# A change to a kernel

A Trainium2 kernel in raw Bass. Each change is traced through the code before it is run; then its result is given, and at the end why.

## The inputs

From the reference program:

~~~python
D_MODEL = 1024
BATCH = 1
SEQ = 512
DEPTH = 2
GRID_W = 64
CTX_LEN = 256
N_EVEN = (DEPTH + 1) // 2
N_ODD = DEPTH // 2
EPS = 1e-6
NA_HEADS = 8
NA_DH = 64
NA_W = NA_HEADS * NA_DH
NA_WIN_R = 8
NA_WIN_C = 16
DN_HEADS = 4
DN_DK = 128
DN_DV = 128
DN_QK_W = DN_HEADS * DN_DK
DN_W = DN_HEADS * DN_DV
DN_CONV_W = 2 * DN_QK_W + DN_W
DN_CONV = 5
DN_CHUNK = 64
MIX0_W = NA_W + DN_W
OFF_DN = 3 * NA_W
OFF_AB = OFF_DN + DN_CONV_W
OFF_Z = OFF_AB + 4 * DN_HEADS
IN0_W = OFF_Z + MIX0_W
HY_W = D_MODEL
HY_ORDER = 2
HY_DIRS = 2
HY_CONV = 3
HY_EMB = 33
HY_BANDS = (HY_EMB - 1) // 2
HY_FFN = 64
HY_TARGET = 1e-2
HY_DECAY_MIN = math.log(HY_TARGET) / 1.5
HY_DECAY_MAX = math.log(HY_TARGET) / 0.3
IN1_W = (HY_ORDER + 1) * HY_W + HY_W
N_MIXERS = 2
NORM_EPS = 1e-6
N_HEADS = 16
N_KV_HEADS = 4
HEAD_DIM = D_MODEL // N_HEADS
KV_GROUP = N_HEADS // N_KV_HEADS
Q_BLOCK = 128
ROPE_THETA = 10000.0
ROPE_PAIRS = HEAD_DIM // 4
RWKV_HEAD = 64
RWKV_HEADS = D_MODEL // RWKV_HEAD
def setup_inputs(seed=0):
    out = dict(first_inputs(seed))
    for name, value in second_inputs(seed + 1).items():
        if name != "x":
            out[name + "_2"] = value
    return out
def setup_inputs(seed=0):
    import zlib
    import numpy as np
    out = dict(_drawn_inputs(seed))
    spreads = {}
    factors = {'rwkv_k_k_2': 4.462, 'rwkv_ln_g_2': 4.603, 'rwkv_ln_b_2': 4.345}
    for name, (base, spread) in spreads.items():
        noise = np.random.default_rng([zlib.crc32(name.encode()), seed]).standard_normal(out[name].shape)
        drawn = base * np.exp(spread * noise) if base else spread * noise
        out[name] = jnp.asarray(drawn.astype(out[name].dtype))
    for name, factor in factors.items():
        out[name] = (out[name] * factor).astype(out[name].dtype)
    return out
~~~

## The kernel

This version passes the check below. Parts that the changes do not touch are left out, as marked.

~~~python
import math
from contextlib import ExitStack
import numpy as np
import concourse.bass as bass
from concourse import mybir
F32 = mybir.dt.float32
ALU = mybir.AluOpType
ACT = mybir.ActivationFunctionType
AX = mybir.AxisListType
ADD, SUB, MUL, MAX, MIN = ALU.add, ALU.subtract, ALU.mult, ALU.max, ALU.min
D = 1024
KT = 8
NX = 512
NC = 256
NT = NX + NC
RNG = ((0, NX), (NX, NC))
# ... lines 17 to 24 left out
    def up(self, *key, by=1):
        self.n += by
        self.count[key] = self.n
        if self.owner is not None:
            self.owner.last = (self.sem, self.n)
        return self.sem, by
    def at(self, *key):
        return self.sem, self.count.get(key, 0)
class Quiet:
    def then_inc(self, *_):
        return self
    def wait_ge(self, *_):
        return self
    def matmul(self, *_, **k):
        return self
    def transpose(self, *_, **k):
        return self
    def activation(self, *_, **k):
        return self
    def tensor_tensor(self, *_, **k):
        return self
    def tensor_scalar(self, *_, **k):
        return self
    def scalar_tensor_tensor(self, *_, **k):
        return self
    def tensor_copy(self, *_, **k):
        return self
# ... lines 52 to 57 left out
    def reciprocal(self, *_, **k):
        return self
# ... lines 60 to 66 left out
    def wait_ge(self, sem, value):
        assert value > 0 or isinstance(self.h, Quiet), (self.name, sem)
        if self.seen.get(id(sem), 0) < value:
            self.h.wait_ge(sem, value)
            self.seen[id(sem)] = value
class Core:
    def __init__(self, nc, es, ins):
        self.nc, self.es, self.ins = nc, es, ins
        self.mem = es.enter_context(nc.sbuf_tensor("mem", [128, MEM], F32))
        ps = es.enter_context(nc.psum_tensor("ps", [128, 8, 512], F32))
        self.ps = [ps[:, i, :] for i in range(8)]
# ... lines 78 to 105 left out
    def take(self, view):
        return self.ring.take(view)
    def spent(self, n, sig, *key):
        self.ring.spent(n, sig, *key)
# ... lines 110 to 118 left out
        at, out = MEM - sum(sizes), []
# ... lines 120 to 123 left out
class Ring:
    def __init__(self, K, name, slots, tag=0):
        self.tag = tag
        self.K, self.name, self.slots, self.fetched, self.taken, self.spent_at = K, name, slots, 0, 0, {}
# ... lines 128 to 142 left out
    def take(self, view):
        n = self.taken
        self.taken += 1
        self.K.pe.wait_ge(*self.landed(n).at(self.tag, n))
        return n, view(self.slots[self.slot(n)])
    def spent(self, n, sig, *key):
        self.spent_at[n] = [(sig, key)]
def kn(n):
    return lambda b: b[:, 0:KT * n].rearrange("p (k n) -> p k n", n=n)
def wsrc(w, c, n):
    return w[:, c:c + n].rearrange("(k p) n -> p k n", p=128)
def group(e, out, pairs, n=None):
    n = n or len(pairs)
    for i, (l, r) in enumerate(pairs):
        ins = e.h.matmul(out, l, r, start=(i == 0), stop=(i == n - 1))
    return ins
# ... lines 159 to 168 left out
    for _ in weave(*streams):
# ... lines 170 to 214 left out
    P = np.zeros((128, 128))
# ... lines 216 to 229 left out
def C(K, n, j=None, w=128):
    o, n_ = CN[n]
    return K.cn[:, o:o + n_] if j is None else K.cn[:, o + j * w:o + (j + 1) * w]
def PVC(K, n, j=0, w=1):
    o, _ = PV[n]
    return K.pvt[:, o + j:o + j + w]
EPS6, EPS128, EPS64, EPSGN, ONE = range(5)
def E_(K, i):
    o, _ = CN["eps"]
    return K.cn[:, o + i:o + i + 1]
def vacant(K, b):
    for sig, key in K.busy.get(b, ()):
        K.pe.wait_ge(*sig.at(*key))
# ... lines 243 to 251 stand in the diff
                b = banks[i % len(banks)]
                vacant(K, b)
                group(pe, K.ps[b][:, 0:rn], ((s[:, k, j * 128:(j + 1) * 128], act(k, r0, rn)) for k in range(KT)), KT).then_inc(*lin.up(tag, i))
                K.busy[b] = [(ev, (tag, i))]
                i += 1
                if beside:
                    next(beside, None)
        K.spent(n, lin, tag, i - 1)
def linear_sp(K, w, cols, beside=None, tiles=2, skip=0):
    for c, m, n in slabs(cols)[skip:]:
        K.fetch(kn(n * 128), wsrc(w, c, n * 128))
        for _ in range(tiles if beside else 0):
            next(beside, None)
def linear_tiles(K, cols, ranges, banks):
    out = []
    for m in range(cols[1] // 128):
        for ri, (r0, rn) in enumerate(ranges):
# ... lines 269 to 271 left out
ALL = tuple(range(8))
def setup(K):
    K.busy = {}
    K.cn = K.alloc(_cnn)
    K.pvt = K.alloc(_pvn)
    K.xall = K.alloc(KT * NT)
    K.xt = K.xall[:, 0:KT * NX].rearrange("p (k n) -> p k n", n=NX)
    K.xc = K.xall[:, KT * NX:KT * NT].rearrange("p (k n) -> p k n", n=NC)
    rows = K.alloc(1024)
    K.rows, K.rowmem = [rows[:, 0:512], rows[:, 512:1024]], rows[:, 0:512]
    K.csmem, K.spare = K.alloc(512), K.alloc(1)
    K.cs = {n: K.csmem[:, j * 256:j * 256 + 256].rearrange("p (a b) -> p a b", b=32) for j, n in enumerate(("c", "c2"))}
    K.mv = {n: K.a3(nt, 2) for n, (_, nt, _) in MODS.items()}
# ... lines 285 to 291 left out
    def act():
        for n in ("c", "c2"):
            K.act.wait_ge(*zero.at(n))
            K.act.h.activation(K.cs[n][:, :, 0:2], PVC(K, n, 0, 16).rearrange("p (a b) -> p a b", b=2), ACT.Silu).then_inc(*gate.up(n))
# ... lines 296 to 304 left out
def mod_stream(K, banks, bq, jobs, ring=None):
# ... lines 306 to 352 left out
        for i, _ in plan:
# ... lines 354 to 365 left out
def scales(K, name, i_sh, i_sc, g, o=None):
# ... lines 367 to 375 left out
    def __init__(self, K, tag, src, ranges, ready, sq, acc, rs, banks, gain=None):
        self.K, self.tag, self.src, self.ready, self.sq, self.acc, self.rsb, self.banks = K, tag, src, ready, sq, acc, rs, banks
        self.R, self.gain = list(enumerate(ranges)), gain
        self.sqs, self.rs, self.out = K.sig("nrm_sq", "act"), K.sig("nrm_rs", "act"), K.sig("nrm_out", "act")
# ... lines 380 to 395 left out
        K, tag, sqs, pl, part = self.K, self.tag, self.sqs, self.pl, self.part
# ... lines 397 to 409 left out
        K, tag, sqs, sm, pl, part = self.K, self.tag, self.sqs, self.sm, self.pl, self.part
# ... lines 411 to 428 left out
        K, tag = self.K, self.tag
        K.act.h.activation(q, ss, ACT.Ln, bias=E_(K, EPS6), scale=1.0 / D).then_inc(*self.rs.up(tag, *name, 0))
        K.act.wait_ge(*self.rs.at(tag, *name, 0))
        K.act.h.activation(q, q, ACT.Exp, scale=-0.5).then_inc(*self.rs.up(tag, *name, 1))
    def chain(self):
        K, tag, V, ml, q, r = self.K, self.tag, self.K.dve, self.ml, self.gain[3], self.rsb
# ... lines 435 to 445 left out
        r0, rn = self.R[ri][1]
        return self.rsb[:, r0:r0 + rn]
    def apply(self, dst, post, late=()):
        return apply_norm(self.K, self.tag, self.src, dst, [x for _, x in self.R], self.factors, post, late)
# ... lines 450 to 453 left out
    for ri, (r0, rn) in enumerate(ranges):
# ... lines 455 to 469 left out
def residual(K, tag, name, gi, cols, ranges, banks, beside=None, ready=None):
    lin, ev = K.sig("lin", "pe"), K.sig("res", "dve")
    K.dve.wait_ge(*modulated(K, name, gi))
    for i, m, ri, r0, rn, p in linear_tiles(K, cols, ranges, banks):
# ... lines 474 to 478 left out
        K.dve.h.scalar_tensor_tensor(out=x, in0=p, scalar=K.mv[name][:, gi * 8 + m, ri:ri + 1], in1=x, op0=MUL, op1=ADD).then_inc(*ev.up(tag, i))
# ... lines 480 to 487 left out
    S = [m[:, i * 768:i * 768 + 768] for i in range(4)]
    return {"all": m, "S": [S[0:2], S[2:4]], "pt": [m[:, 3072:4608], m[:, 4608:6144]],
            "st": [[K.alloc(2) for _ in range(2)] for _ in range(4)]}
def attend(K, tag, pairs, R, ready, bias_in=None):
# ... lines 492 to 494 left out
    mx, rc, pd = (K.sig(f"at_{x}", "dve") for x in ("max", "recip", "copy"))
# ... lines 496 to 500 left out
    before = [sum(groups(j) for j in range(i)) for i in range(n)]
# ... lines 502 to 573 left out
        V = K.dve
# ... lines 575 to 599 left out
    def act():
        A = K.act
        for i in range(n + 2):
            if i < n:
                P = of(i)
                for o in range(2):
                    A.wait_ge(*mx.at(tag, i, o))
                    if i >= 2:
                        A.wait_ge(*tr.at(tag, i - 2, groups(i - 2) - 1))
                    A.h.activation(weights(i, o), weights(i, o) if P.bias else scores(i, o), ACT.Exp, bias=stat(i, o, 0), scale=-1.0 if P.bias else 1.0, accum_out=stat(i, o, 1)).then_inc(*ex.up(tag, i, o))
            if 0 <= i - 2 and jobs[i - 2][1] == of(i - 2).nqt - 1:
                p = jobs[i - 2][0]
                A.wait_ge(*vl.at(tag, i - 2))
                for j, (dst, src) in enumerate(pairs[p].out(K.ps[6])):
                    ins = A.h.activation(dst, src, ACT.Copy)
                ins.then_inc(*ov.up(tag, p))
            if 0 <= i - 1 < n:
                for g in range(groups(i - 1) - 1):
                    dst, src = unload(A, i - 1, g)
                    A.h.activation(dst, src, ACT.Copy).then_inc(*pa.up(tag, i - 1, g))
            yield
# ... lines 621 to 632 left out
def even(K):
    I = K.ins
    mark0 = K.top
    K.id64 = K.alloc(64)
# ... lines 637 to 641 left out
    A, B = scaled(K, "e_mod_b", 0, o)
    loaded = lambda ri, k: (K.sig("ld_ctx" if ri else "ld_x"), (0,))
    mem = ot.rearrange("p k n -> p (k n)")
# ... lines 645 to 648 left out
    for _ in range(3):
# ... lines 650 to 659 left out
    K.top = mark1
    deltanet(K, ht, hap, ot)
    K.fence()
    K.top = mark1
    n = even_out(K, hap, ot)
    K.fence()
    K.top = mark0
    return n
def neighbourhood(K, ht, hap, ot):
    I, W = K.ins, K.ins["e_w_in"]
# ... lines 670 to 675 left out
    lin, ea, ev = K.sig("lin", "pe"), K.sig("qk_copy", "act"), K.sig("v_copy", "dve")
    ldm, ldb, bad = K.sig("ld_mask"), [K.sig("ld_bias0"), K.sig("ld_bias1")], K.sig("bias_mask", "pool")
    mx = K.sig("at_max", "dve")
# ... lines 679 to 695 left out
        for i, m, ri, r0, rn, p in linear_tiles(K, (0, 512), RNG[:1], ALL):
# ... lines 697 to 699 left out
        for i, m, ri, r0, rn, p in linear_tiles(K, (512, 512), RNG, ALL):
# ... lines 701 to 725 left out
        dst = by_col(ot[:, p, :])
# ... lines 727 to 772 left out
    I, W = K.ins, K.ins["e_w_in"]
    qT, kT = K.a3(4, NX), K.a3(4, NT)
    kt, vt = K.a3(6, 512), K.a3(6, 512)
    G, BE, AB, T1, T2 = K.a3(6, 8), K.a3(6, 8), K.a3(6, 16), K.a3(6, 8), K.a3(6, 8)
# ... lines 777 to 782 left out
    K.top = mark2
# ... lines 784 to 790 left out
    rs = [K.alloc(NT) for _ in range(2)]
    zero, lin, ones, tr = K.sig("dn_pad0", "pool"), K.sig("lin", "pe"), K.sig("dn_ones", "pe"), K.sig("dn_turn", "pe")
# ... lines 793 to 797 left out
    banks = (0, 1, 2, 3)
# ... lines 799 to 818 left out
        for ri, (r0, rn) in enumerate(ranges(j)):
# ... lines 820 to 913 left out
        K.busy[4] = [(dv, ("ab",))]
# ... lines 915 to 921 left out
    def act():
        K.act.wait_ge(*dv.at("t1"))
        K.act.h.activation(BE, AB[:, :, 8:16], ACT.Sigmoid).then_inc(*va.up("be"))
        K.act.h.activation(T2, T1, ACT.Abs).then_inc(*va.up("abs"))
        K.act.wait_ge(*va.at("abs"))
        K.act.h.activation(T2, T2, ACT.Exp, scale=-1.0).then_inc(*va.up("exp"))
        K.act.wait_ge(*va.at("exp"))
        K.act.h.activation(T2, T2, ACT.Ln, bias=E_(K, ONE)).then_inc(*va.up("ln"))
        K.act.h.activation(ea, PVC(K, "a_log", 0, 8), ACT.Exp).then_inc(*va.up("ea"))
        for d in range(2):
            K.act.wait_ge(*dv.at("e2", d))
            K.act.h.activation(EGC[:, d], GC[:, d], ACT.Exp).then_inc(*va.up("egc", d))
            K.act.h.activation(EGL[:, d], GL[:, d], ACT.Exp).then_inc(*va.up("egl", d))
            K.act.h.activation(E2[:, d], E2[:, d], ACT.Exp).then_inc(*va.up("e2", d))
    def dve():
        V = K.dve
# ... lines 938 to 950 left out
        V.h.tensor_scalar(G, T1, -1.0, None, MUL).then_inc(*dv.up("G"))
# ... lines 952 to 964 left out
    held = K.ring.slots[K.ring.slot(first + 2)]
# ... lines 966 to 972 left out
    S = K.rows
# ... lines 974 to 995 left out
        K.busy[a] = [(ux, (d, i, "x"))] + ([(ex, (d, i, "qs"))] if x else [])
# ... lines 997 to 1000 left out
        K.busy[b] = [(ux, (d, i, "L"))]
# ... lines 1002 to 1012 left out
        s, q, U, T, P = 1 - d, d, RI[d]["U"], RI[d]["T"], RI[d]["P"]
# ... lines 1014 to 1016 left out
        K.busy[c] = [(inv.cp, (inv.key, "T", 6))]
# ... lines 1018 to 1024 left out
        K.busy[a] = [(inv.cp, (inv.key, "P", 6))]
# ... lines 1026 to 1052 left out
        kk = p[3 * d + 1]
        for e in range(2):
            K.dve.h.tensor_tensor(m3(Lc[d])[on(e)], part(kk, e, e), part(em[d], e, e), MUL).then_inc(*ux.up(d, i, "L", e))
        K.dve.h.tensor_tensor(m3(Lo[d])[on(s)], part(kk, s, q), part(em[d], s, q), MUL).then_inc(*ux.up(d, i, "L"))
# ... lines 1057 to 1072 left out
        dst = part(ub[d][i % 2], q, s).rearrange("p (g h) w -> p h g w", h=2)
        src = K.two(3 * d)[on(q), :, 0:128].rearrange("p h (g w) -> p h g w", w=64)
# ... lines 1075 to 1088 left out
        K.act.h.activation(em[d], em[d], ACT.Exp, scale=-1.0).then_inc(*ex.up(d, i, "em"))
# ... lines 1090 to 1119 left out
        K.pool.h.tensor_tensor(m3(Lc[d]), m3(Lc[d]), strength(d, tt, slice(0, 128), 128), MUL).then_inc(*scl.up(d, i, "L"))
# ... lines 1121 to 1273 left out
    def act():
        for sig, key in K.od_done:
            K.act.wait_ge(*sig.at(*key))
        for h in range(4):
            K.act.h.activation(gm[h], ot[:, 4 + h, :], ACT.Square).then_inc(*sq.up(h, 0))
        for h in range(4):
            K.act.wait_ge(*sm.at(h))
            K.act.h.activation(gm[h], K.ps[h], ACT.Ln, bias=E_(K, EPS6), scale=1.0 / 128).then_inc(*sq.up(h, 1))
            K.act.wait_ge(*sq.at(h, 1))
            K.act.h.activation(gm[h], gm[h], ACT.Exp, scale=-0.5).then_inc(*sq.up(h, 2))
# ... lines 1284 to 1291 left out
def gate_and_out(K, tag, wz, zcols, wo, src, sil, mod, mods=None, banks=ALL, m0=0, ready=None):
    zs, zm, lin = K.sig("z_silu", "act"), K.sig("z_mul", "dve"), K.sig("lin", "pe")
# ... lines 1294 to 1301 left out
    def act():
        for i, m, ri, r0, rn, p in linear_tiles(K, zcols, RNG[:1], banks):
            K.act.wait_ge(*lin.at(tag + "z", i))
            if i >= 2:
                K.act.wait_ge(*zm.at(tag, m0 + i - 2))
            K.act.h.activation(sil[i % 2], p, ACT.Silu).then_inc(*zs.up(tag + "z", i))
# ... lines 1308 to 1349 left out
def hyena_consts():
# ... lines 1351 to 1353 left out
    fold = np.stack([np.cos(th) + np.sin(th), np.cos(th) - np.sin(th)])
    unfold = np.transpose(fold, (0, 2, 1)) / 1024
    t = np.concatenate([np.arange(0, 512, 2), np.arange(1, 512, 2)])
    ph = np.pi * np.outer(t, low + 0.5) / 512
    filt = np.stack([np.cos(ph), np.sin(ph)])
    tiles = lambda a: np.transpose(a.reshape(2, -1, 128, a.shape[2]), (2, 0, 1, 3))
# ... lines 1360 to 1363 left out
    feats = np.concatenate([tl[:, None], np.cos(fw), -np.sin(fw)], axis=1).T
# ... lines 1365 to 1382 left out
def hyena(K, norm):
# ... lines 1384 to 1386 left out
    F, Fi, Fh = m4(2, 512), m4(4, 256), m4(4, 256)
    xs = K.xall[:, KT * NX:KT * NT]
    w1, w2, h2 = K.alloc(64), K.alloc(64), K.alloc(512)
    ht = K.a3(KT, NX)
# ... lines 1391 to 1397 stand in the diff
    sn, sa, ff = K.sig("hy_sine", "dve"), K.sig("hy_sin", "act"), K.sig("hy_ffn", "pe")
    sc1 = lambda n: PVC(K, n)[0:64, :]
    def ffn_pe():
        for l, (w, x) in enumerate(((w1[0:33, :], fe[0:33, :]), (w2[0:64, :], h1[0:64, :]))):
            vacant(K, l)
            for s in lw:
# ... lines 1404 to 1408 left out
    def ffn_dve():
        for l, (dst, tmp, f, b) in enumerate(((h1, yo[:, 4, :], "f1", "b1"), (h2, yo[:, 5, :], "f2", "b2"))):
            K.dve.wait_ge(*ff.at(l))
            sine_dve(K, l, dst[0:64, :], K.ps[l][0:64, :], sc1(f), sc1(b), tmp[0:64, :])
# ... lines 1413 to 1427 left out
    s0, s1, acc, rs, g0, g1, gacc, grs, c0, c1, cacc, crs = K.tail(*(512,) * 8, *(256,) * 4)
# ... lines 1429 to 1437 left out
def long_convolutions(K, ht, yo, F, Fi, Fh, h2, xs, sq, hap, lf):
    I, wi = K.ins, K.ins["o_w_in"]
    G, Y = K.a3(8, 512), K.a3(8, 512)
# ... lines 1441 to 1444 left out
    fold = [K.alloc(512) for _ in range(2)]
    half = [K.alloc(256) for _ in range(2)]
    odd = lambda f: f in (1, 2)
# ... lines 1448 to 1452 left out
    w3, ss, lin, gm, tu, fw, iv = (K.sig(n, "pe") for n in ("hy_w3", "hy_ss", "lin", "hy_G", "hy_turn", "hy_fwd", "hy_inv"))
    fl, cv, gc, ml, mx = (K.sig(n, "dve") for n in ("hy_filt", "hy_conv", "hy_Gc", "hy_mul", "hy_mix"))
    sqr, pd, ut, go, dc = (K.sig(n, "act") for n in ("hy_sq", "hy_pad", "hy_UT", "hy_Go", "hy_half"))
    hs, ad, fo = K.sig("hy_sum", "pool"), K.sig("hy_add", "pool"), K.sig("hy_fold", "pool")
    rounds = [(hf * 2 + o, hf, o) for hf in range(2) for o in range(2)]
    tiles = {}
# ... lines 1459 to 1469 left out
    def conv_pe(it, hf, o, ts):
        for t in ts:
            c = order[it, t]
            b = 4 + c % 2
            if t[1] % 2 == 0:
                cur[0:2] = K.take(kn(256))
            n, s = cur
            vacant(K, b)
            group(K.pe, K.ps[b], ((s[:, k, (t[1] % 2) * 128:(t[1] % 2) * 128 + 128], hap(k, 0, NX)) for k in range(KT)), KT).then_inc(*lin.up("hc", c))
            K.busy[b] = [(pd, (c,))]
            if t[1] % 2:
                K.spent(n, lin, "hc", c)
# ... lines 1482 to 1489 left out
    def conv_dve(it, hf, o, ts):
        for t in ts:
            c, V = order[it, t], K.dve
            dst = u[:, t[1], :] if t[0] == "u" else xx[t[1] % 2]
# ... lines 1494 to 1525 left out
    def pe():
        for it, hf, o in rounds:
# ... lines 1528 to 1548 left out
            for g in range(4):
                c, fs = g // 2, slice(g % 2 * 128, g % 2 * 128 + 128)
                for h in range(2):
# ... lines 1552 to 1559 left out
                    ins = group(K.pe, K.ps[b], [(Fh[:, c, tt, fs], (H[0] if c else HS)[:, tt, :]) for tt in (2 * h, 2 * h + 1)])
                    K.busy[b] = [(gc, (it, g, 1))]
                ins.then_inc(*gm.up(it, g))
            for j in range(4):
# ... lines 1564 to 1566 left out
                for i in range(4):
                    ins = K.pe.h.transpose(K.ps[b][:, i * 128:(i + 1) * 128], fold[j % 2][:, i * 128:(i + 1) * 128], C(K, "ident"))
# ... lines 1569 to 1571 left out
            for f in range(4):
                for c in range(2):
                    b = 2 * (f % 2) + c
                    vacant(K, b)
# ... lines 1576 to 1592 stand in the diff
                if i < 8:
                    K.act.wait_ge(*fl.at(it, i))
# ... lines 1595 to 1598 left out
                    elif it:
                        K.act.wait_ge(*(ad.at(it - 1, 3, i // 2) if i % 2 else mx.at(it - 1, 2 + i // 2, 3)))
                    K.act.h.activation(qs[i % 4], H[i // 4][:, i % 4, :], ACT.Square).then_inc(*sqr.up(it, i))
                if i - 2 in (3, 7):
                    d = (i - 2) // 4
                    K.act.wait_ge(*ss.at(it, i - 2))
                    K.act.h.activation(qs[3], K.ps[3], ACT.Ln, bias=E_(K, EPS6)).then_inc(*sqr.up(it, "l", d))
                    K.act.wait_ge(*sqr.at(it, "l", d))
                    K.act.h.activation(qs[3], qs[3], ACT.Exp, scale=-0.5).then_inc(*sqr.up(it, "r", d))
            conv_act(it, tiles[it][0])
# ... lines 1609 to 1707 left out
    def take(self):
        self.n, s = self.K.take(lambda b: b[:, 0:self.kt * 512].rearrange("p (k n) -> p k n", n=256))
        s = s.rearrange("p (j h) n -> p j h n", h=2)
        self.a = lambda r, h: s[:, :, h - 1, r * 128 - 128:r * 128]
# ... lines 1712 to 1827 left out
    def act():
        for i, (kind, c, j, m, u) in enumerate(units):
            if i != 1:
                u.first()
            if i == 0:
                units[1][4].first()
            if kind == "g":
                for n in RESULTS:
                    K.act.wait_ge(*sv.at(u.key, n))
                    K.act.h.activation(sg[n], sg[n], ACT.Silu).then_inc(*sil.up(tag, m, n))
# ... lines 1838 to 2013 left out
    def act():
        for i in range(n + 1):
            if i < n:
                rn = tiles[i][4]
                K.act.wait_ge(*lin.at("aq", i))
                if i >= 2:
                    K.act.wait_ge(*sm.at(i - 2))
                K.act.h.activation(sq[i % 2][:, 0:rn], K.ps[i % 4][:, 0:rn], ACT.Square).then_inc(*va.up("sq", i))
            if i >= 1:
                j = i - 1
                rn = tiles[j][4]
                w = rs[j % 2][:, 0:rn]
                q = tiles[j][0] == "q"
                K.act.wait_ge(*sm.at(j))
                if j >= 2:
                    K.act.wait_ge(*vc.at(j - 2))
                K.act.h.activation(w, K.ps[4 + j % 2][:, 0:rn], ACT.Ln, bias=E_(K, EPS64 if q else EPS6), scale=1.0 if q else 1.0 / 64).then_inc(*va.up("ln", j))
                K.act.wait_ge(*va.at("ln", j))
                K.act.h.activation(w, w, ACT.Exp, scale=-0.5).then_inc(*va.up("rs", j))
# ... lines 2033 to 2112 left out
def rwkv_inputs(K, hw, ha, hg, norm):
# ... lines 2114 to 2120 left out
    lin, out, sp_ = K.sig("lin", "pe"), K.sig("pj_out", "act"), K.sig("spill")
# ... lines 2122 to 2134 left out
    def lerp(n, k):
        _, j, _, _, rngs, _ = jobs[n]
        w = rngs[-1][0] + rngs[-1][1]
        K.dve.h.scalar_tensor_tensor(out=mixes[n % 2][:, k, 0:w], in0=xx[:, k, 0:w], scalar=PVC(K, "mix", j * 8 + k), in1=u[:, k, 0:w], op0=MUL, op1=ADD).then_inc(*lp.up(j, k))
    def dve():
        for k in range(KT):
# ... lines 2141 to 2147 left out
        for n in range(1, 6):
            if n >= 2:
                K.dve.wait_ge(*lin.at(jobs[n - 2][0], count(jobs[n - 2]) - 1))
            for k in range(KT):
                lerp(n, k)
    def pe():
        for n, (tag, j, _, cols, rngs, _) in enumerate(jobs):
# ... lines 2155 to 2161 stand in the diff
        K.act.h.dma_start(K.spill, K.xt).then_inc(*sp_.up(by=16))
        for tag, j, _, cols, rngs, to in jobs:
            for i, m, ri, r0, rn, p in linear_tiles(K, (0, cols), rngs, ALL):
                K.act.wait_ge(*lin.at(tag, i))
                if cols == 128:
                    K.act.h.activation(to[0][:, r0:r0 + rn], p, to[1]).then_inc(*out.up(tag, i))
                    continue
                s = st[t % 4]
                if t >= 4:
                    K.act.wait_ge(*s.at(t - 4))
                K.act.h.activation(stage[t % 4][:, 0:rn], p, ACT.Copy).then_inc(*out.up(tag, i))
                K.act.wait_ge(*out.at(tag, i))
                K.act.h.dma_start(K.rkv[m][:, to + r0:to + r0 + rn], stage[t % 4][:, 0:rn]).then_inc(*s.up(t, by=16))
                t += 1
        return t
# ... lines 2177 to 2246 left out
    def act(self, b):
        K, key, n = self.K, self.key, self.np
        yield
        for l in range(1, 6):
            K.act.wait_ge(*self.pr.at(key, "v", l))
            K.act.h.activation(self.R["T"][:, 0:self.n], K.ps[b + 2][:, 0:self.n], ACT.Copy).then_inc(*self.cp.up(key, "T", l))
            K.act.wait_ge(*self.pr.at(key, "p", l))
            K.act.h.activation(split(self.R["P"], n), both(K, b, n), ACT.Copy).then_inc(*self.cp.up(key, "P", l))
            yield
            yield
# ... lines 2257 to 2288 left out
class Scan:
    def __init__(self, K, hw, ha, hg, id64):
# ... lines 2291 to 2305 left out
        for d in range(2):
            L = {"kr": sc(2 * NT), "kd": sc(NT), "b": sc(NT), "kk": sc(1024), "lr": sc(1024)}
# ... lines 2308 to 2316 left out
        self.fp, self.fa, self.fd, self.fg = K.sig("fr_prod", "pe"), K.sig("fr_act", "act"), K.sig("fr_dve", "dve"), K.sig("fr_pool", "pool")
        self.wp, self.wa, self.wd, self.wg = K.sig("wk_prod", "pe"), K.sig("wk_copy", "act"), K.sig("wk_mask", "dve"), K.sig("wk_rt", "pool")
        self.sp, self.sd, self.sg = K.sig("st_prod", "pe"), K.sig("st_new", "dve"), K.sig("st_first", "pool")
        self.np, self.na, self.nd = K.sig("fi_prod", "pe"), K.sig("fi_act", "act"), K.sig("fi_dve", "dve")
        self.out = K.sig("fi_out", "dve")
    def run(self):
# ... lines 2323 to 2326 left out
        K.pool.h.memset(m3(self.rst)[:, :, 0:1], 0.0).then_inc(*own.up("rst"))
        for f, w, z in ((self.front_pe, self.work_pe, self.finish_pe), (self.front_act, self.work_act, self.finish_act),
                        (self.front_dve, self.work_dve, self.finish_dve), (self.front_pool, self.work_pool, self.finish_pool)):
            run(f(0))
            for hp in range(9):
                streams = ([z(hp - 1)] if hp else []) + ([weave(w(hp, 0), w(hp, 1))] if hp < 8 else []) + ([self.later(f(hp + 1))] if hp < 7 else [])
# ... lines 2333 to 2339 stand in the diff
        K = self.K
        K.settle(K.sp)
# ... lines 2342 to 2355 left out
    def front_pe(self, hp):
        K, fp, fa, fd = self.K, self.fp, self.fa, self.fd
        w2, a2, g2, r, k, v = self.part(hp)
        P = K.pe
        yield
        for ri, (r0, rn) in enumerate(RNG):
            vacant(K, 6 + ri)
            P.wait_ge(*fa.at(hp, "sq"))
            P.h.matmul(K.ps[6 + ri][:, 0:rn], C(K, "bones"), self.en[:, r0:r0 + rn], start=True, stop=True).then_inc(*fp.up(hp, "ss", ri))
            K.busy[6 + ri] = [(fd, (hp, "max", ri))]
        yield
        P.wait_ge(*self.loaded(hp))
        for g, (p0, n) in enumerate(PAIRS):
            vacant(K, 6 + g)
# ... lines 2370 to 2375 stand in the diff
                vacant(K, 6 + d)
                P.h.matmul(K.ps[6 + d][:, 0:rn], a2[ds, :], self.ha[ds, r0:r0 + rn], start=True, stop=True).then_inc(*fp.up(hp, d, "a", ri))
                K.busy[6 + d] = [(fa, (hp, d, "a", ri))]
            yield
        for d in range(2):
            ds = slice(64 * d, 64 * d + 64)
            for ri, (r0, rn) in enumerate(RNG):
# ... lines 2383 to 2391 stand in the diff
        A.wait_ge(*fd.at(hp, "kk0"))
        if hp:
            A.wait_ge(*fg.at(hp - 1, 1, "b"))
            A.wait_ge(*fd.at(hp - 1, 1, "kd"))
        A.h.activation(en, self.kk, ACT.Square).then_inc(*fa.up(hp, "sq"))
# ... lines 2397 to 2401 left out
        for g, (p0, n) in enumerate(PAIRS):
# ... lines 2403 to 2409 stand in the diff
                self.keys_read(A, hp, d)
                A.wait_ge(*fp.at(hp, d, "a", ri))
# ... lines 2412 to 2426 stand in the diff
        K, fp, fa, fd, fg = self.K, self.fp, self.fa, self.fd, self.fg
        V, en, ep = K.dve, self.en, self.ep
        w2, a2, g2, r, k, v = self.part(hp)
        V.wait_ge(*self.loaded(hp))
        if hp:
            V.wait_ge(*fg.at(hp - 1, 1, "b0"))
        V.h.tensor_scalar(self.kk, k, PVC(K, "k_k", hp), None, MUL).then_inc(*fd.up(hp, "kk0"))
        yield
        for ri, (r0, rn) in enumerate(RNG):
            V.wait_ge(*fp.at(hp, "ss", ri))
# ... lines 2437 to 2446 stand in the diff
            L = self.lane[d]
            yield
            V.wait_ge(*K.sig("pool_own", "pool").at("rst"))
            if d:
                V.wait_ge(*fg.at(hp, 0, "b"))
            V.wait_ge(*(fd.at(hp, 0, "kd") if d else fd.at(hp, "kk")))
            for ri, (r0, rn) in enumerate(RNG):
                o = slice(r0, r0 + rn) if d == 0 else slice(r0 + rn - 1, r0 - 1 if r0 else None, -1)
                V.wait_ge(*fa.at(hp, d, "w", ri))
                V.h.tensor_tensor_scan(en[:, o], self.rst[:, 0:rn], ep[:, o], 0.0, MUL, ADD).then_inc(*fd.up(hp, d, "sum", ri))
            yield
            self.keys_read(V, hp, d)
            V.wait_ge(*fa.at(hp, d, "a", 1))
# ... lines 2460 to 2480 stand in the diff
            V.h.tensor_tensor(L["kd"], L["kd"], en, MUL).then_inc(*fd.up(hp, d, "kd"))
            yield
# ... lines 2483 to 2493 stand in the diff
                if hp >= 2:
                    G.wait_ge(*self.np.at(hp - 2, "bon"))
                G.h.tensor_copy(bon, L["kd"][:, 0:512]).then_inc(*fg.up(hp, d, "bon"))
# ... lines 2497 to 2507 stand in the diff
        key, n = ("rw", hp, d, x), PAIRS[1 - x][1]
        before = ("rw", hp, d, 0) if x else ("rw", hp - 1, d, 1) if hp else None
        return Inverse64(K, key, before, L, d, d, m3(L["L"][:, 0:n * 128]), n, self.id64)
    def work_pe(self, hp, d):
        K, fd, fg, fa, wp, wa, wd = self.K, self.fd, self.fg, self.fa, self.wp, self.wa, self.wd
        L, P, b = self.lane[d], K.pe, 3 * d
        for x in range(2):
# ... lines 2515 to 2518 left out
            def turned(name, src):
                vacant(K, b + 2)
# ... lines 2521 to 2527 stand in the diff
            turned("kk", "kkt")
            yield
            claim(K, b, wd, *key, "lr")
            P.wait_ge(*fd.at(hp, d, "kd"))
            if x:
                keys = L["kr"].rearrange("p (a n) -> p a n", n=NT)
                P.wait_ge(*fd.at(hp, d, "rt"))
# ... lines 2535 to 2537 left out
            else:
                many(K, n, BY_HE, by_rows(K, b, "chunks"), (heady(L["kd"], p0), heady(L["kkt"], p0))).then_inc(*wp.up(*key, "lr"))
# ... lines 2540 to 2576 left out
    def work_act(self, hp, d):
        K, wp, wa = self.K, self.wp, self.wa
        L, A, b = self.lane[d], K.act, 3 * d
        for x in range(2):
# ... lines 2581 to 2583 left out
            def turned(name):
                A.wait_ge(*wp.at(*key, name))
                dst = h3(L["kk"])[:, 0:2 * n, 0:64] if name == "kk" else m3(L[name][:, 0:w])
# ... lines 2587 to 2611 left out
    def work_dve(self, hp, d):
        K, wp, wa, wd, fd = self.K, self.wp, self.wa, self.wd, self.fd
# ... lines 2614 to 2616 left out
        for x in range(2):
            p0, n = PAIRS[1 - x]
            key, w = (hp, d, x), n * 128
            wc = self.WC[hp % 2][d]
# ... lines 2621 to 2640 left out
            yield
            cols = slice(p0 * 128, p0 * 128 + w)
# ... lines 2643 to 2648 stand in the diff
            yield
            if x:
# ... lines 2651 to 2675 left out
    def finish_pe(self, hp):
        K, wd, sd, sg, sp, np_, na, nd, out = self.K, self.wd, self.sd, self.sg, self.sp, self.np, self.na, self.nd, self.out
        P = K.pe
        w2, a2, g2, r, k, v = self.part(hp)
# ... lines 2680 to 2715 left out
    def finish_act(self, hp):
        K, np_, na = self.K, self.np, self.na
        A = K.act
# ... lines 2719 to 2734 left out
    def finish_dve(self, hp):
        K, wd, sd, sp, np_, na, nd, out = self.K, self.wd, self.sd, self.sp, self.np, self.na, self.nd, self.out
        V = K.dve
        w2, a2, g2, r, k, v = self.part(hp)
        wkv, bon, ga, gb = self.wkv, self.bon[hp % 2], self.ga, self.gb
        for i in range(11):
            for d in range(2):
# ... lines 2742 to 2745 left out
                if i == 1:
                    V.wait_ge(*wd.at(hp, d, 1, "ps"))
# ... lines 2748 to 2753 stand in the diff
            V.wait_ge(*(nd.at(hp, "wkv", 0) if d else wd.at(hp, 1, 1, "wkv")))
            V.h.tensor_tensor(wkv, wkv, K.ps[6 + d], ADD).then_inc(*nd.up(hp, "wkv", d))
        yield
        yield
        yield
        V.wait_ge(*na.at(hp, "rs"))
# ... lines 2760 to 2767 stand in the diff
        V.h.tensor_tensor(ga, ga, gb, ADD).then_inc(*nd.up(hp, "ga2"))
        yield
        V.wait_ge(*np_.at(hp, "g"))
        V.wait_ge(*nd.at(hp, "ga2"))
        V.h.tensor_tensor(self.yo[:, hp, :], ga, K.ps[6], MUL).then_inc(*out.up(hp))
        yield
    def finish_pool(self, hp):
        K, wd, sg = self.K, self.wd, self.sg
        G = K.pool
        for d in range(2):
            c = SEQ_RW[d][0]
            G.wait_ge(*wd.at(hp, d, 1, "ps"))
            if hp:
                G.wait_ge(*self.np.at(hp - 1, "y", d))
            G.h.tensor_copy(self.M[d][:, 0:64], self.PS[d][:, cs(c)]).then_inc(*sg.up(hp, d))
# ... lines 2783 to 2787 left out
def m3(ap):
    return ap.rearrange("p (c w) -> p c w", w=64)
# ... lines 2790 to 2861 left out
def head_weights(i):
    o = np.zeros((8, 128, 384), np.float32)
    def cols(w):
# ... lines 2865 to 2887 left out
def kernel(**inputs):
# ... lines 2889 to 2896 left out
    spill = nc.dram_tensor("spill", (128, 8, 512), F32).ap()
# ... lines 2898 to 2903 left out
~~~

## The check

Each version is built for the chip and then run in the instruction-level simulator with its race detector on. The run must end, and the outputs must be finite and agree with the reference within bounds. A version can fail by a data race, a semaphore race, a deadlock, NaN or inf, wrong values, a read of memory that it has not written, or a refusal by the build. The simulator fills memory that was never written with NaN and refuses most reads of bytes that still belong to an earlier tile.

## Change 1, to the kernel above

~~~diff
--- before.py
+++ after.py
@@ -243,9 +243,24 @@
 def slabs(cols, mslab=2):
     nm = cols[1] // 128
     return [(cols[0] + m * 128, m, min(mslab, nm - m)) for m in range(0, nm, mslab)]
-def linear_pe(K, tag, cols, act, ranges, banks, ev, beside=None):
+def linear_pe(K, tag, cols, act, ranges, banks, ev, beside=None, across=0):
     pe, lin, i = K.pe, K.sig("lin", "pe"), 0
-    for c, m, w in slabs(cols):
+    if across:
+        (r0, rn), = ranges
+        held = [K.take(kn(256)) for _ in range(across)]
+        for j in range(2 * across):
+            vacant(K, banks[j])
+        for k in range(KT):
+            x = act(k, r0, rn)
+            for j in range(2 * across):
+                ins = pe.h.matmul(K.ps[banks[j]][:, 0:rn], held[j // 2][1][:, k, j % 2 * 128:j % 2 * 128 + 128], x, start=k == 0, stop=k == KT - 1)
+                if k == KT - 1:
+                    ins.then_inc(*lin.up(tag, j))
+                    K.busy[banks[j]] = [(ev, (tag, j))]
+                    if j % 2:
+                        K.spent(held[j // 2][0], lin, tag, j)
+        i = 2 * across
+    for c, m, w in slabs(cols)[across:]:
         n, s = K.take(kn(w * 128))
         for j in range(w):
             for (r0, rn) in ranges:
@@ -1391,7 +1406,7 @@
     yo = K.a3(KT, NX)
     fe, h1 = yo[:, 6, :], yo[:, 7, :]
     lf, lw = [K.sig(f"ld_dft{i}") for i in range(3)], [K.sig(f"ld_ffn{i}") for i in range(3)]
-    for s, dst, src in zip(lf + lw, (F, Fi, Fh, w1[0:33, :], w2[0:64, :], fe[0:33, :]), ("fold", "unfold", "filt", "o_ffn_w1", "o_ffn_w2", "feats")):
+    for s, dst, src in zip(lw + lf, (w1[0:33, :], w2[0:64, :], fe[0:33, :], F, Fi, Fh), ("o_ffn_w1", "o_ffn_w2", "feats", "fold", "unfold", "filt")):
         K.act.h.dma_start(dst, I[src]).then_inc(*s.up(by=16))
     A, B, tsc = scales(K, "o_mod_b", 0, 1, "o_norm_g")
     hap = norm.apply(lambda k, r0, rn: ht[:, k, r0:r0 + rn], modulate(K, A, B), [tsc])
@@ -1576,17 +1591,20 @@
                     ins = group(K.pe, K.ps[b], [(F[:, c, tt, f * 128:f * 128 + 128], UT[:, 2 * (c ^ odd(f)) + tt, :]) for tt in range(2)])
                     K.busy[b] = [(ml, (it, f, 3))]
                 ins.then_inc(*fw.up(it, f))
-            for j in range(4):
-                if j >= 2:
-                    conv_pe(it, hf, o, tiles[it][1][j - 2:j - 1])
-                b = 6 + j % 2
-                vacant(K, b)
-                K.pe.wait_ge(*ad.at(it, 3, 1))
+            for js in ((0, 1), (2,), (3,)):
+                if js[0]:
+                    conv_pe(it, hf, o, tiles[it][1][js[0] - 2:js[0] - 1])
+                for j in js:
+                    vacant(K, 6 + j % 2)
                 for i in range(2):
-                    ins = group(K.pe, K.ps[b][:, 256 * i:256 * i + 256],
-                                [(Y[:, 4 * (i ^ odd(f)) + f, j * 128:(j + 1) * 128], Fi[:, i ^ odd(f), f, :]) for f in range(4)])
-                ins.then_inc(*iv.up(it, j))
-                K.busy[b] = [(mx, (it, j, 1))]
+                    for f in range(4):
+                        c = i ^ odd(f)
+                        K.pe.wait_ge(*ad.at(it, f, c))
+                        for j in js:
+                            ins = K.pe.h.matmul(K.ps[6 + j % 2][:, 256 * i:256 * i + 256], Y[:, 4 * c + f, j * 128:(j + 1) * 128], Fi[:, c, f, :], start=f == 0, stop=f == 3)
+                            if f == 3 and i:
+                                ins.then_inc(*iv.up(it, j))
+                                K.busy[6 + j % 2] = [(mx, (it, j, 1))]
     def act():
         for it, hf, o in rounds:
             for i in range(10):
@@ -2155,7 +2173,7 @@
             def mixed(k, r0, rn):
                 K.pe.wait_ge(*lp.at(j, k))
                 return mixes[n % 2][:, k, r0:r0 + rn]
-            linear_pe(K, tag, (0, cols), mixed, rngs, ALL, out)
+            linear_pe(K, tag, (0, cols), mixed, rngs, ALL, out, across=0 if n else 3)
     def act():
         t = 0
         K.act.wait_ge(*K.sig("nrm_mul", "dve").at("m0", 0, KT - 1))
@@ -2333,7 +2351,7 @@
                 run(*streams)
         self.loads()
     def later(self, front):
-        for _ in range(26):
+        for _ in range(22):
             yield
         yield from front
     def loads(self):
@@ -2370,6 +2388,7 @@
             turn(K, K.ps[6 + g], v, p0, n).then_inc(*fp.up(hp, "v", g))
             K.busy[6 + g] = [(fa, (hp, "v", g))]
         yield
+        yield
         for ri, (r0, rn) in enumerate(RNG):
             for d in range(2):
                 ds = slice(64 * d, 64 * d + 64)
@@ -2383,9 +2402,8 @@
                 vacant(K, 6 + ri)
                 P.h.matmul(K.ps[6 + ri][:, 0:rn], w2[ds, :], self.hw[ds, r0:r0 + rn], start=True, stop=True).then_inc(*fp.up(hp, d, "w", ri))
                 K.busy[6 + ri] = [(fa, (hp, d, "w", ri))]
-            yield
-            yield
-            yield
+            for _ in range(6):
+                yield
     def front_act(self, hp):
         K, fp, fa, fd, fg = self.K, self.fp, self.fa, self.fd, self.fg
         A, en, ep = K.act, self.en, self.ep
@@ -2403,7 +2421,10 @@
             A.wait_ge(*fp.at(hp, "v", g))
             A.h.activation(self.vtok[hp % 2][:, p0 * 128:(p0 + n) * 128], K.ps[6 + g][:, 0:n * 128], ACT.Copy).then_inc(*fa.up(hp, "v", g))
         A.wait_ge(*fd.at(hp, "max", 1))
-        A.h.activation(en, en, ACT.Sqrt).then_inc(*fa.up(hp, "sqrt"))
+        A.h.activation(en, en, ACT.Ln).then_inc(*fa.up(hp, "ln"))
+        A.wait_ge(*fa.at(hp, "ln"))
+        A.h.activation(en, en, ACT.Exp, scale=-0.5).then_inc(*fa.up(hp, "rs"))
+        yield
         yield
         for ri, (r0, rn) in enumerate(RNG):
             for d in range(2):
@@ -2412,15 +2433,26 @@
                 A.h.activation(self.lane[d]["b"][:, r0:r0 + rn], K.ps[6 + d][:, 0:rn], ACT.Sigmoid, bias=PVC(K, "a0", d * 8 + hp)).then_inc(*fa.up(hp, d, "a", ri))
             yield
         for d in range(2):
+            e3, c = m3(ep), 63 * (1 - d)
             for ri, (r0, rn) in enumerate(RNG):
                 A.wait_ge(*fp.at(hp, d, "w", ri))
                 if d or hp:
-                    A.wait_ge(*(fd.at(hp, 0, "wc") if d else fd.at(hp - 1, 1, "wc")))
+                    A.wait_ge(*(fd.at(hp, 0, "q0") if d else fd.at(hp - 1, 1, "q0")))
+                    A.wait_ge(*(fa.at(hp, 0, "wc") if d else fa.at(hp - 1, 1, "wc")))
                 A.h.activation(ep[:, r0:r0 + rn], K.ps[6 + ri][:, 0:rn], ACT.Sigmoid, bias=PVC(K, "w0", d * 8 + hp)).then_inc(*fa.up(hp, d, "w", ri))
+            yield
             yield
             A.wait_ge(*fd.at(hp, d, "sum", 1))
             A.h.activation(ep, en, ACT.Exp, scale=-EXPH).then_inc(*fa.up(hp, d, "ep"))
             A.h.activation(en, en, ACT.Exp, scale=EXPH).then_inc(*fa.up(hp, d, "en"))
+            yield
+            A.wait_ge(*fd.at(hp, "kk"))
+            A.h.activation(m3(self.lane[d]["kkt"])[:, :, 63 - c:64 - c], m3(self.kk)[:, :, 63 - c:64 - c], ACT.Copy).then_inc(*fa.up(hp, d, "kkt"))
+            A.wait_ge(*fa.at(hp, d, "ep"))
+            if hp >= 2:
+                A.wait_ge(*self.out.at(hp - 2))
+            A.h.activation(self.WC[hp % 2][d], e3[:, :, c], ACT.Copy).then_inc(*fa.up(hp, d, "wc"))
+            yield
             yield
             yield
     def front_dve(self, hp):
@@ -2437,10 +2469,9 @@
             V.h.tensor_scalar(en[:, r0:r0 + rn], K.ps[6 + ri][:, 0:rn], 1e-24, None, MAX).then_inc(*fd.up(hp, "max", ri))
         yield
         yield
-        V.wait_ge(*fa.at(hp, "sqrt"))
-        V.h.reciprocal(en, en).then_inc(*fd.up(hp, "rec"))
-        V.wait_ge(*fd.at(hp, "rec"))
+        V.wait_ge(*fa.at(hp, "rs"))
         V.h.tensor_tensor(self.kk, self.kk, en, MUL).then_inc(*fd.up(hp, "kk"))
+        yield
         yield
         yield
         for d in range(2):
@@ -2460,21 +2491,19 @@
             V.h.tensor_scalar(L["kd"], L["b"], -1.0, PVC(K, "k_a", hp), ADD, MUL).then_inc(*fd.up(hp, d, "kd0"))
             V.wait_ge(*fd.at(hp, d, "kd0"))
             V.h.scalar_tensor_tensor(out=L["kd"], in0=L["kd"], scalar=1.0, in1=k, op0=ADD, op1=MUL).then_inc(*fd.up(hp, d, "kd1"))
+            yield
             V.wait_ge(*fa.at(hp, d, "ep"))
             if hp:
                 V.wait_ge(*self.wg.at(hp - 1, d))
             V.h.tensor_tensor(L["rt"], r, ep[:, 0:512], MUL).then_inc(*fd.up(hp, d, "rt"))
+            yield
             k3, e3, q3 = m3(self.kk), m3(ep), m3(L["kkt"])
             V.wait_ge(*fd.at(hp, "kk"))
             if d == 0:
                 V.h.tensor_tensor(q3[:, :, 1:64], k3[:, :, 1:64], e3[:, :, 0:63], MUL).then_inc(*fd.up(hp, d, "q0"))
-                V.h.tensor_copy(q3[:, :, 0:1], k3[:, :, 0:1]).then_inc(*fd.up(hp, d, "kkt"))
-                wc = e3[:, :, 63]
             else:
                 V.h.tensor_tensor(q3[:, :, 0:63], k3[:, :, 0:63], e3[:, :, 1:64], MUL).then_inc(*fd.up(hp, d, "q0"))
-                V.h.tensor_copy(q3[:, :, 63:64], k3[:, :, 63:64]).then_inc(*fd.up(hp, d, "kkt"))
-                wc = e3[:, :, 0]
-            V.h.tensor_copy(self.WC[hp % 2][d], wc).then_inc(*fd.up(hp, d, "wc"))
+            yield
             V.wait_ge(*fd.at(hp, d, "kd1"))
             V.wait_ge(*fg.at(hp, d, "bon"))
             V.wait_ge(*fa.at(hp, d, "en"))
@@ -2483,11 +2512,14 @@
     def front_pool(self, hp):
         K, fa, fd, fg = self.K, self.fa, self.fd, self.fg
         G, bon = K.pool, self.bon[hp % 2]
-        for _ in range(5):
+        for _ in range(6):
             yield
         for d in range(2):
             L = self.lane[d]
             yield
+            yield
+            G.wait_ge(*fd.at(hp, d, "kd0"))
+            G.h.tensor_tensor(L["b"], L["b"], self.kk, MUL).then_inc(*fg.up(hp, d, "b0"))
             yield
             G.wait_ge(*fd.at(hp, d, "kd1"))
             if d == 0:
@@ -2497,11 +2529,11 @@
             else:
                 G.wait_ge(*fg.at(hp, 0, "bon"))
                 G.h.tensor_tensor(bon, bon, L["kd"][:, 0:512], ADD).then_inc(*fg.up(hp, d, "bon"))
-            G.wait_ge(*fd.at(hp, "kk"))
-            G.h.tensor_tensor(L["b"], L["b"], self.kk, MUL).then_inc(*fg.up(hp, d, "b0"))
+            yield
             G.wait_ge(*fa.at(hp, d, "en"))
             G.wait_ge(*fg.at(hp, d, "b0"))
             G.h.tensor_tensor(L["b"], L["b"], self.en, MUL).then_inc(*fg.up(hp, d, "b"))
+            yield
             yield
     def inverse(self, hp, d, x):
         K, L = self.K, self.lane[d]
@@ -2521,7 +2553,8 @@
                 K.busy[b + 2] = [(wa, (*key, name))]
                 turn(K, K.ps[b + 2], L[src], p0, n).then_inc(*wp.up(*key, name))
             claim(K, b, wa, *key, "L")
-            P.wait_ge(*fd.at(hp, d, "kkt"))
+            P.wait_ge(*fd.at(hp, d, "q0"))
+            P.wait_ge(*fa.at(hp, d, "kkt"))
             P.wait_ge(*fg.at(hp, d, "b"))
             many(K, n, BY_HE, by_rows(K, b, "chunks"), (heady(L["kkt"], p0), heady(L["b"], p0))).then_inc(*wp.up(*key, "L"))
             yield
@@ -2643,6 +2676,7 @@
             if hp:
                 V.wait_ge(*self.nd.at(hp - 1, "wkv", 1))
             V.wait_ge(*wp.at(*key, "ps"))
+            V.wait_ge(*self.fa.at(hp, d, "wc"))
             V.h.tensor_tensor(split(self.PH[d][:, cols], n), same(self.id64, n), both(K, b, n), SUB).then_inc(*wd.up(*key, "ph"))
             wide = wc[:, 2 * p0:2 * (p0 + n)].rearrange("p (i e) -> p e i", e=2).unsqueeze(3).broadcast_to([128, 2, n, 64])
             V.h.tensor_tensor(split(self.PS[d][:, cols], n), both(K, b, n, 64, 256), wide, MUL).then_inc(*wd.up(*key, "ps"))
@@ -2748,6 +2782,9 @@
                     if hp:
                         V.wait_ge(*np_.at(hp - 1, "y", d))
                 V.h.scalar_tensor_tensor(out=self.M[d][:, cs(i)], in0=K.ps[6 + d][:, 0:64], scalar=self.WC[hp % 2][d][:, c:c + 1], in1=self.PS[d][:, cs(c)], op0=MUL, op1=ADD).then_inc(*sd.up(hp, d, i))
+            if i == 8:
+                V.wait_ge(*self.fg.at(hp, 1, "bon"))
+                V.h.scalar_tensor_tensor(out=bon, in0=bon, scalar=PVC(K, "r_k", hp), in1=r, op0=MUL, op1=MUL).then_inc(*nd.up(hp, "bon"))
             yield
         for d in range(2):
             V.wait_ge(*np_.at(hp, "y", d))
@@ -2760,8 +2797,6 @@
         V.h.tensor_tensor(ga, ga, gb, MUL).then_inc(*nd.up(hp, "ga0"))
         V.wait_ge(*nd.at(hp, "ga0"))
         V.h.tensor_scalar(ga, ga, PVC(K, "ln_g", hp), PVC(K, "ln_b", hp), MUL, ADD).then_inc(*nd.up(hp, "ga1"))
-        V.wait_ge(*self.fg.at(hp, 1, "bon"))
-        V.h.scalar_tensor_tensor(out=bon, in0=bon, scalar=PVC(K, "r_k", hp), in1=r, op0=MUL, op1=MUL).then_inc(*nd.up(hp, "bon"))
         V.wait_ge(*np_.at(hp, "bon"))
         V.h.tensor_tensor(gb, K.ps[7], v[:, 0:512], MUL).then_inc(*nd.up(hp, "bv"))
         V.wait_ge(*nd.at(hp, "bv"))
~~~

### Trace

**Step 1, inventory.**
- `linear_pe`: new `across`; holds three ring slabs, walks k outermost over `banks[0..5]`, signals `lin`.
- Hyena loads: issue order on the ACT queue only; semaphores `ld_ffn*`, `ld_dft*`.
- Hyena inverse: j=0,1 interleaved over banks 6 and 7; waits `ad(it,f,c)`.
- `rwkv_inputs`: `across=3` for job 0.
- `later`: 26 becomes 22. `front_pe`: more yields.
- `front_act`: Ln/Exp replace Sqrt; ACT now writes the edge column of `kkt` and `WC`.
- `front_dve`: reciprocal and two copies removed; yields added.
- `front_pool`: `b0` moved ahead of `bon`.
- `work_pe`, `work_dve`: new waits on `q0`, `fa kkt`, `fa wc`.
- `finish_dve`: the `bon` product moves to i == 8.

**Step 2, `across`.** Are the tile numbers unchanged? Slab s, half h gives j = 2s+h, so j = 0..5 match the old i for one range, and `i = 2 * across` resumes at 6, bank 6. At k=0 six matmuls have start=True, one in each bank. At k=3 they have neither flag. At k=7 stop, and `lin.up(tag, j)` rises for j=0 to 5 in order. TensorE completes matmuls in program order, so each value means its own tile is finished. Six groups are open at once, but in six banks; the Trainium skill's PSUM page makes only groups in one bank and quadrant clash.

`K.spent(held[j // 2][0], lin, tag, j)` fires at j = 1, 3, 5, the last reader of each slab. The remaining slabs `[across:]` take ring entries in the same order as before. `mixed` waits `lp.at(j, k)` before the six reads of that k. It is called inside its own loop trip, so n and j are current.

Three slots must be live at once. `held = K.ring.slots[K.ring.slot(first + 2)]` in the other block speaks for at least three; the ring's construction is left out. The unpacking `(r0, rn), = ranges` needs job 0 to have one range; `jobs` is left out too. Neither is shown to fail.

**Step 3, hyena loads.** Each DMA has its own semaphore, zipped with its own destination in the new order: w1, w2, fe take `lw`; F, Fi, Fh take `lf`. The pairing is preserved.

**Step 4, inverse transform.** For js=(0,1): both banks are vacated, then i=0, f=0..3 fills columns 0:256 of both, then i=1 fills 256:512. Does the second start=True break the first half? It clears bits, not data, and by then the first half has no more matmuls to come. For i=0, c runs 0,1,1,0; for i=1, 1,0,0,1. The pairing Y[4c+f], Fi[c,f] is the old one.

The waits are now per plane. The old wait was `ad.at(it, 3, 1)`; the last new one, i=1 f=3, is the same key, so anything that follows is covered. Whether `ad(it,f,c)` publishes exactly plane 4c+f stands in left-out lines; the key shape agrees. `iv` rises for j=0 and then 1, as before. For js=(2,), the slice is 0:1; for (3,), 1:2, so the ring order stays.

**Step 5, the reciprocal root.** The DVE clamps to 1e-24; Ln gives about -55.3, and Exp with scale -0.5 about 1e12. That is finite and equals 1/sqrt. The wait on `fa ln` orders the two ACT instructions. The DVE's read of `kk0` without `rec`: `fa rs` follows ACT's wait on `fd max 1`, a later count of the same DVE semaphore than `kk0`. Ordered.

**Step 6, `ep` and `en`.** ACT overwrites `ep` for d=1 after `q0(hp,0)` and `fa wc(hp,0)`. The `rt` read precedes `q0` on DVE, and the edge read is `wc`. All the readers are named. For `en`, the d=1 scan waits `fg(hp,0,"b")` and `fd(hp,0,"kd")`, both after `fa en`; unchanged.

**Step 7, edge column.** c=63 for d=0 writes column 0; c=0 for d=1 writes column 63. DVE writes 1:64 or 0:63, disjoint elements. PE waits on both `q0` and `fa kkt` before the first read. The source `kk` is guarded by `fd kk`.

Can the next head's `kk0` overwrite `kk` while ACT still reads it for (hp,1)? Of the readers of `kk`, `kk0` waits only on `fg(hp,1,"b0")`, which does not imply it. However, `front(hp+1)` is emitted after 22 ticks of `work(hp)`. There DVE takes `lr` from PE, which follows PE's `fa kkt` wait, and `V.wait_ge(*self.fa.at(hp, d, "wc"))` comes in the first x trip. `wc` follows `kkt` on ACT. This closes if that trip lies within 22 ticks; the `lr` stage, at tick 2 on PE, already makes it likely.

Old reads of `kkt` by PE for hp-1: ACT has already called `keys_read(A, hp, d)` for both d. Its body is left out, but DVE relies on it before rewriting `kd`, which is read with `kkt` in the same `lr` product.

**Step 8, `WC`.** The slot hp%2 was last read in `finish_dve(hp-2)`. ACT waits `self.out.at(hp - 2)`, DVE's last signal there. Could this block ACT for ever? That finish is emitted in the same round, eleven ticks plus a handful, while `wc` is issued more than 22 ticks in. The finish's ACT work is thus already queued ahead. Readers wait `fa wc` in `work_dve`, and the finish reads follow on the same queue.

**Step 9, pool.** `b0` overwrites `L["b"]` after `kd0`, its only DVE reader. The removed wait on `fd kk` is implied: `kk` is an earlier count of `fd` than `kd0`. `bon` and `b` keep their waits. The order b0, bon, b meets DVE's kd0, kd1, then kd, which waits `bon`; no cycle.

**Step 10, tick shift.** `a` on ACT was at 26+3 and is now at 22+4, given one hidden layout, so the `keys_read` wait is queued three ticks earlier. Would it precede an ACT copy that PE needs for its last key read of hp-1? One x trip takes L, kk, lr and an inverse whose ACT part has at least eleven yields, so the second trip's `lr` lies around the high teens or low twenties. Tick 26 looks later, though the exact count is left out.

**Step 11, `bon` in finish.** At i == 8 DVE waits `fg(hp,1,"bon")`, from an earlier round. PE's product waits on `nd bon`, now simply earlier. `ga2` still waits `bv`, a later count than `ga1`. `bon` is rewritten by the pool only after `np(hp-2,"bon")`. Sound.

**Step 12, weighing.** No fault is established. The riskiest new access is ACT's edge write into `kkt`, closed by `keys_read` before it and by `P.wait_ge(*fa.at(hp, d, "kkt"))` after it. What remains is a possible deadlock from the shorter delay, or an unseen lookup of a removed key. The forecast is that the version passes.

Verdict before the run: it passes the check (chance of passing: 77 in 100).

### Result

The version passed the check. It also gave the right result on a Trainium2 chip.

## Why change 1 passed

A near version failed with a data race:

~~~text
RaceCondition: Single-core race (core 0)
READ(mem) without proper synchronization with prior op WRITE(mem) which is Pool instruction #648, but this READ is only synchronized with Pool instructions through #647.
Prior Instruction I-29859 :  PL TensorTensor wait:S[fr_dve]>=5 out=[dt.float32@mem_set+25086:[[49100, 128], [1, 768]]] in=[dt.float32@mem_set+25086:[[49100, 128], [1, 768]], dt.float32@mem_set+8605:[[49100, 128], [1, 768]]] op=AluOpType.mult  update:S[fr_pool]++1
[cut]
~~~

From that version to this one (the hunks that bear on the fault; 11 others are left out):

~~~diff
--- before.py
+++ after.py
@@ -2508,7 +2519,7 @@
             yield
             yield
-            G.wait_ge(*fa.at(hp, d, "a", 1))
-            G.wait_ge(*fd.at(hp, "kk"))
+            G.wait_ge(*fd.at(hp, d, "kd0"))
             G.h.tensor_tensor(L["b"], L["b"], self.kk, MUL).then_inc(*fg.up(hp, d, "b0"))
+            yield
             G.wait_ge(*fd.at(hp, d, "kd1"))
             if d == 0:
~~~

The easiest place to break was `front_pool`. `b0` multiplies `L["b"]` in place by `self.kk`, while DVE's `kd0` must read the unmultiplied sigmoid value from the same buffer. `G.wait_ge(*fd.at(hp, d, "kd0"))` holds the Pool write until that read has finished. It also covers the older needs: DVE waited on `fa.at(hp, d, "a", 1)` before `kd0`, and `kk` is an earlier DVE count.

The near version waited only on `fa.at(hp, d, "a", 1)` and `fd.at(hp, "kk")`, both of which can be met before `kd0`. Its message shows the Pool multiply with output and first input at 25086 and `wait:S[fr_dve]>=5`. Counted as in the code before change 1, `kk0`, two `max`, `rec` and `kk` give 5, the first head's `kk`; the near version would then still have `rec`, since without it `kk` is count 4. The reader is cut off; it is likely the `kd0` `tensor_scalar` over `L["b"]`. Before change 1, `b0` stood after the wait on `kd1`, which follows `kd0`, so the same in-place write was protected.

The deciding rule comes from the code and the message: an in-place write on one engine needs a wait that covers the other engine's last read of the old value. The Trainium skill's overview says that engines synchronise only through semaphores. This version also gave the right result on the chip.

The trace in hindsight. Step 9 decided it: `b0` overwrites `L["b"]` after `kd0`, its only DVE reader, with `kk` an earlier count. It closed this in one sentence, and step 12 ranked the `kkt` edge write as riskier. Steps 2, 4, 7, 8 and 10 rested partly on left-out lines: the ring's size, `jobs`, the publisher of `ad`, `keys_read`, and the tick counts. Step 11's claim that PE's product waits on `nd bon` lies in left-out `finish_pe`. The result settles the doubts over three live slots, one range, missing keys and the shortened delay for this build.

To carry over. When an in-place multiply is moved ahead of other work on its engine, check that its waits still cover the other engine's last reader of the old value, and not only the producers of its inputs.
